# A change to a kernel

A Trainium2 kernel in Tile. Each change is traced through the code before it is run; then its result is given, and at the end why.

## The inputs

From the reference program:

~~~python
D_MODEL = 1024
BATCH = 1
SEQ = 2048
DEPTH = 2
DEC_BATCH = 8
DEC_SEQ = 8
PAST_LEN = 16384
PAGE_SIZE = 128
N_MIXERS = 2
N_A_LAYERS = (DEPTH + N_MIXERS - 1) // N_MIXERS
N_B_LAYERS = DEPTH // N_MIXERS
N_MEM = 256
X_WIDTH = D_MODEL // 4
X_HEADS = 4
X_HEAD_DIM = X_WIDTH // X_HEADS
GDN_WIDTH = 3 * D_MODEL // 4
GDN_DK = 128
GDN_DV = 128
GDN_HEADS = GDN_WIDTH // GDN_DV
QKV_WIDTH = GDN_HEADS * (2 * GDN_DK + GDN_DV)
GDN_CONV = 4
GDN_CHUNK = 64
SC_WIDTH = 3 * D_MODEL // 4
SC_CONV = 3
BRANCH_WIDTH = GDN_WIDTH + X_WIDTH
COLS_A = QKV_WIDTH + 2 * GDN_HEADS + BRANCH_WIDTH + X_WIDTH
COLS_B = 3 * SC_WIDTH + BRANCH_WIDTH + X_WIDTH
EPS = 1e-6
kernel_name = 'hybrid_gdn_shortconv_memxattn_step'
_drawn_inputs = setup_inputs
def setup_inputs(seed: int = 0) -> dict:
    key = jax.random.key(seed)
    ks = jax.random.split(key, 24)
    def nrm(k, shape, scale):
        return jax.random.normal(k, shape, jnp.float32) * scale
    dt = jnp.exp(jax.random.uniform(ks[11], (N_A_LAYERS, GDN_HEADS), jnp.float32,
                                    np.log(1e-3), np.log(1e-1)))
    return {
        'x_prompt': nrm(ks[0], (BATCH, SEQ, D_MODEL), 1.0),
        'x_sample': nrm(ks[1], (DEC_BATCH, DEC_SEQ, D_MODEL), 1.0),
        'mem_prompt': nrm(ks[2], (BATCH, N_MEM, D_MODEL), 1.0),
        'state_gdn': nrm(ks[3], (N_A_LAYERS, DEC_BATCH, GDN_HEADS, GDN_DK, GDN_DV), 0.05),
        'state_gdn_conv': nrm(ks[4], (N_A_LAYERS, DEC_BATCH, GDN_CONV - 1, QKV_WIDTH), 1.0),
        'state_sconv': nrm(ks[5], (N_B_LAYERS, DEC_BATCH, SC_CONV - 1, SC_WIDTH), 1.0),
        'cache_mem_k': nrm(ks[6], (DEPTH, DEC_BATCH, N_MEM, X_HEADS, X_HEAD_DIM), 1.0),
        'cache_mem_v': nrm(ks[7], (DEPTH, DEC_BATCH, N_MEM, X_HEADS, X_HEAD_DIM), 1.0),
        'norm_g': 1.0 + nrm(ks[8], (DEPTH, D_MODEL), 0.02),
        'w_in_a': nrm(ks[9], (N_A_LAYERS, D_MODEL, COLS_A), D_MODEL ** -0.5),
        'conv_w_a': nrm(ks[10], (N_A_LAYERS, GDN_CONV, QKV_WIDTH), GDN_CONV ** -0.5),
        'a_log': jnp.log(jax.random.uniform(ks[12], (N_A_LAYERS, GDN_HEADS), jnp.float32, 1.0, 16.0)),
        'dt_bias': dt + jnp.log(-jnp.expm1(-dt)),
        'o_norm_g': 1.0 + nrm(ks[13], (N_A_LAYERS, GDN_DV), 0.02),
        'w_in_b': nrm(ks[14], (N_B_LAYERS, D_MODEL, COLS_B), D_MODEL ** -0.5),
        'conv_w_b': nrm(ks[15], (N_B_LAYERS, SC_CONV, SC_WIDTH), SC_CONV ** -0.5),
        'mem_norm_g': 1.0 + nrm(ks[16], (D_MODEL,), 0.02),
        'w_mem_kv': nrm(ks[17], (DEPTH, D_MODEL, 2 * X_WIDTH), D_MODEL ** -0.5),
        'w_out': nrm(ks[18], (DEPTH, BRANCH_WIDTH, D_MODEL), BRANCH_WIDTH ** -0.5),
        'final_norm_g': 1.0 + nrm(ks[19], (D_MODEL,), 0.02),
    }
def setup_inputs(seed=0):
    import zlib
    import numpy as np
    out = dict(_drawn_inputs(seed))
    spreads = {}
    factors = {'o_norm_g': 3.9, 'mem_norm_g': 8.116, 'final_norm_g': 8.02, 'cache_mem_k': 3.434}
    for name, (base, spread) in spreads.items():
        noise = np.random.default_rng([zlib.crc32(name.encode()), seed]).standard_normal(out[name].shape)
        drawn = base * np.exp(spread * noise) if base else spread * noise
        out[name] = __import__('jax').numpy.asarray(drawn.astype(out[name].dtype))
    for name, factor in factors.items():
        out[name] = (out[name] * factor).astype(out[name].dtype)
    return out
~~~

## The kernel

This version passes the check below. Parts that the changes do not touch are left out, as marked.

~~~python
from contextlib import ExitStack, contextmanager
# ... lines 2 to 11 stand in the diff
AF = mybir.ActivationFunctionType
ALU = mybir.AluOpType
AX = mybir.AxisListType
PSUM = bass.MemoryType.PSUM
DRAM = bass.MemoryType.DRAM
P = 128
D = 1024
KB = 8
NT = 4
TOK = 512
NS = 64
# ... lines 23 to 33 left out
MS = 4096.0
GS = 64.0
ATN = 3
X1 = 20
# ... lines 38 to 42 left out
NSTR = 2
X_PRIO = (0, 0)
NSTR0 = 4
# ... lines 46 to 50 left out
NT0 = 4
EAGER = False
# ... lines 53 to 56 left out
class Flag:
    def __init__(self):
        self.on = False
        self.t = 0.0
    def ok(self):
        return self.on
class Credit:
    def __init__(self, fl, n):
        self.fl = fl
        self.n = n
        self.t = 0.0
    def get(self, k=1):
        while self.n < k or self.t > self.fl.cur.t:
            yield Need(self, k)
        self.n -= k
# ... lines 72 to 77 stand in the diff
    def ok(self):
        return self.credit.n >= self.k
    @property
    def t(self):
        return self.credit.t
class Job:
    def __init__(self, prio, gen, t, seq, name):
        self.prio, self.gen, self.t, self.seq, self.name = prio, gen, t, seq, name
        self.eng = None
        self.ready = t
        self.on = None
def where(g):
    while g.gi_yieldfrom is not None and hasattr(g.gi_yieldfrom, "gi_frame"):
# ... lines 91 to 93 left out
class Flow:
    def __init__(self):
        self.clk = {"PE": 0.0, "DVE": 0.0, "ACT": 0.0, "POOL": 0.0, "DMA": 0.0}
        self.jobs = []
        self.seq = 0
        self.cur = Job(0, None, 0.0, 0, "top")
    def op(self, eng, cost):
        j = self.cur
        t = j.t if j.eng in (None, eng) else j.t + HOPS[j.eng, eng] + EXTRA
        start = max(self.clk[eng], t)
        self.clk[eng] = j.t = start + cost
        j.eng = eng
# ... lines 106 to 116 left out
    def spawn(self, prio, gen, name=""):
        self.seq += 1
        done = Flag()
        j = Job(prio, self._wrap(gen, done), self.cur.t, self.seq, name)
        self.jobs.append(j)
        self.jobs.sort(key=lambda x: (x.prio, x.seq))
        return done
# ... lines 124 to 126 left out
    def set(self, flag, after=0.0):
        flag.on = True
        flag.t = self.cur.t + after
# ... lines 130 to 170 left out
class Eng:
    def __init__(self, fl, name, eng, in_psum):
        self._a = (fl, name, eng, in_psum)
    def __getattr__(self, fn):
        fl, name, eng, in_psum = self._a
        f = getattr(eng, fn)
        def cost(out, args, kw):
# ... lines 178 to 182 left out
            if name == "DVE":
                if fn == "tensor_reduce":
                    return 64.0 + 1.04 * count(args[0])
                half = all(x.dtype == F16 for x in aps)
                if fn in ("tensor_copy", "tensor_scalar"):
                    half = not any(in_psum(x) for x in aps)
# ... lines 189 to 209 left out
):
# ... lines 211 to 214 left out
    sp = ctx.enter_context(tc.tile_pool(name="sp", bufs=2))
    gp = ctx.enter_context(tc.tile_pool(name="gp", bufs=2))
    tp = ctx.enter_context(tc.tile_pool(name="tp", bufs=2))
# ... lines 218 to 220 left out
    ctx.enter_context(tc.manual_schedule(engines={ET.PE, ET.DVE, ET.Activation, ET.Pool, ET.SP}))
    fl = Flow()
    psum_names = set()
    def in_psum(ap):
        return ap.tensor.name in psum_names
    V = Eng(fl, "DVE", nc.vector, in_psum)
    A = Eng(fl, "ACT", nc.scalar, in_psum)
    G = Eng(fl, "POOL", nc.gpsimd, in_psum)
    def mm(out, lhsT, rhs, start=True, stop=True):
# ... lines 230 to 236 stand in the diff
        nc.tensor.transpose(out, in_, ident)
    def dma(out, in_):
# ... lines 239 to 247 left out
    def wait(*flags):
        for f in flags:
            if not f.on or f.t + HOP > fl.cur.t:
                yield f
    NPC, NTMP, NW = 12, 4, 8
    pc = Credit(fl, NPC)
    tmpc = Credit(fl, NTMP)
    srawc = Credit(fl, 2)
    wrawc = Credit(fl, 2)
    whlc = Credit(fl, NW)
    ppc = Credit(fl, 2)
    gc_ = Credit(fl, 4)
    Sc = Credit(fl, 2)
    bigc = Credit(fl, 4)
# ... lines 262 to 269 stand in the diff
    def const(shape, dt, name):
        return cp.tile(shape, dt, tag=name, name=name)
    def bc(ap, shape):
        return ap.to_broadcast(shape)
# ... lines 274 to 279 left out
    def pbank():
        return psum("pp", [P, TOK], 2, "psp")
    def gbank(name):
        return psum("g", [P, 4, P], 4, name)
    def sbank(name):
        return psum("S", [P, 4, P], 2, name)
    def piece(name, w=TOK):
        return sp.tile([P, w], F32, tag="pc", name=name, bufs=NPC)
    def tmp(name, w=TOK):
        return sp.tile([P, w], F32, tag="tmp", name=name, bufs=NTMP)
    def k1(name, dt=F32):
        return gp.tile([P, 2, P], dt, tag="k1", name=name, bufs=NK1)
    def k2(name, dt=F32):
        return gp.tile([P, 4, P], dt, tag="k2", name=name, bufs=NK2)
    def kq16(name):
        return gp.tile([P, 2, P], F16, tag="kq", name=name, bufs=NKQ)
    def kh(name, bufs=2):
        return gp.tile([P, P], F32, tag=name, name=name, bufs=bufs)
    def big(name):
        return bigp.tile([P, 2, KB, TOK], F16, tag="big", name=name)
    def tiny(tag, n=4, bufs=3):
        return tp.tile([P, n], F32, tag=tag, name=tag, bufs=bufs)
    def hs_tile(name):
        return sp.tile([P, 2, KB, NS], F16, tag="hs", name=name, bufs=1)
    def cols(x):
# ... lines 305 to 310 stand in the diff
    nc.gpsimd.memset(mhalf, -0.5)
    def load(ap, shape, name):
        t = const(shape, F32, name)
# ... lines 314 to 317 left out
    def pow2(am, n, sc_out, inv_out):
        m = tp.tile([P, n], F32, tag="p2m", name="p2m")
        V.tensor_scalar(m, am, 1e-30, None, op0=ALU.max)
        b = tp.tile([P, n], F32, tag="p2b", name="p2b")
# ... lines 322 to 330 stand in the diff
    V.tensor_reduce(gmx[:, 2:3], mg, axis=AX.X, op=ALU.max, apply_absolute_value=True)
# ... lines 332 to 338 stand in the diff
        return gs, ginv[:, i:i + 1]
    gs0, inv0 = gain(ng[:, 0], 0)
    gs1, inv1 = gain(ng[:, 1], 1)
    mgs, minv = gain(mg, 2)
    class W:
        def __init__(self, ap, inv_h, ncols=P):
            self.ap, self.inv_h, self.ncols = ap, inv_h, ncols
            self.ready = Flag()
        def free(self):
            whlc.put()
    def prep(w, raw, own=True):
        n = w.ncols
# ... lines 351 to 360 stand in the diff
            V.tensor_tensor(w.isc, w.inv, w.inv_h, op=ALU.mult)
        if n == P:
            w.t = wp.tile([P, 2, KB, n], F16, tag="whl", name="whl", bufs=NW)
        else:
            w.t = const([P, 2, KB, n], F16, "whl_s")
# ... lines 366 to 370 left out
        for i in range(2):
# ... lines 372 to 376 left out
            G.tensor_tensor(h1[:, cs], rf[:, cs], h0[:, cs], op=ALU.subtract)
# ... lines 378 to 381 left out
    class Mem:
        def __init__(self, u):
            self.u = u
            self.ncols = P
            self.ap = mem_d[:, :, u * P:(u + 1) * P]
            self.ready = Flag()
        def free(self):
            whlc.put()
    def mem_norm(w, raw):
        w.t = wp.tile([P, 2, KB, P], F16, tag="whl", name="hm", bufs=NW)
        def get_H():
# ... lines 393 to 404 left out
    def weights(ws):
# ... lines 406 to 409 left out
        if first:
# ... lines 411 to 417 left out
            yield from wait(*[fl.spawn(FP, one(w, room[:, i]), f"w{i}") for i, w in enumerate(first)])
# ... lines 419 to 427 left out
        for i, w in enumerate(ws):
# ... lines 429 to 432 left out
            if isinstance(w, Mem):
                yield from wait(fl.spawn(2, mem_norm(w, raw), "mem"))
# ... lines 435 to 451 left out
    for l, (Wl, att, at) in enumerate(((WA, ATT_A, MEM_A), (WB, ATT_B, MEM_B))):
# ... lines 453 to 467 left out
    def proj(ps, w, H, every=1):
# ... lines 469 to 475 left out
    def row_scale(X, flags, N, summer, tm, eager=False):
        tmpc, tmp = tm
        n = min(N, P)
        C = N // n
        yield from gc_.get()
        bank = gbank("rb").rearrange("p c f -> p (c f)")
# ... lines 482 to 536 left out
    def norm_split(X, flags, N, gs, get_H, summer=None, free=None, tm=None, nstr=NSTR, eager=False):
        tm = tm or (tmpc0, tmp0)
        tmpc, tmp = tm
        rb = yield from row_scale(X, flags, N, summer, tm, eager)
        H = yield from get_H()
        def strand(i):
            for k in range(i, KB, nstr):
                yield from tmpc.get()
                hs = tmp("nhs", N)
                V.scalar_tensor_tensor(hs, X[k], gs[:, k:k + 1], rb[:, :N], op0=ALU.mult, op1=ALU.mult)
                if free is not None:
                    free()
                yield
                A.activation(H[:, 0, k], hs, AF.Copy)
                yield
                (V if tm[0] is x1c and k % XV == 0 or tm[0] is not x1c and k % 2 == 0 else G).tensor_tensor(H[:, 1, k], hs, H[:, 0, k], op=ALU.subtract)
                tmpc.put()
                yield 0
        yield from wait(*[fl.spawn(fl.cur.prio, strand(i), "norm") for i in range(nstr)])
        gc_.put()
    H = [None] * (NT + 1)
    Hf = [Flag() for _ in range(NT + 1)]
    xuc = Credit(fl, 2)
    UN = TOK // 2
    xunits = [[Flag(), Flag()] for _ in range(NT)]
    def half(name, w=UN):
        return k1(name).rearrange("p z f -> p (z f)")[:, :w]
    def XSUM(t):
        return (None, None, None, None)[t]
    def x_unit(t, u):
# ... lines 567 to 572 stand in the diff
            f = Flag()
# ... lines 574 to 586 stand in the diff
    hs_cur = [None]
    def xs_norm():
        yield from wait(Hf[XS_AFTER])
        yield from pc.get()
# ... lines 591 to 593 left out
        def get_H():
            return hs_cur[0]
            yield
        yield from norm_split(cols(xs_t), None, NS, gs0, get_H)
        pc.put()
        H[NT] = hs_cur[0]
        fl.set(Hf[NT])
    QK = 2 * TARGET + 7 - 15
    KV = [None, None]
    kisc = [const([P, 2], F32, f"kisc{l}") for l in range(2)]
    visc = [const([P, 2], F32, f"visc{l}") for l in range(2)]
    def kv_proj(l):
# ... lines 606 to 631 left out
        for j in range(2):
# ... lines 633 to 644 left out
            w.free()
# ... lines 646 to 654 left out
        for m in hm:
            m.free()
# ... lines 657 to 663 stand in the diff
    sLh = const([P, P], F16, "sLh")
    negm = const([P, P], F16, "negm")
    masks = const([P, 6, P], F16, "masks")
    bd8 = const([P, P], F32, "bd8")
    negm8 = const([NS, NS], F16, "negm8")
    bsel = const([NS, SB], F32, "bsel")
    triU8 = const([NS, NS], F32, "triU8")
    def select(out, in_, pattern, op, base, cm):
        G.affine_select(out, in_, pattern=pattern, compare_op=op, fill=0.0, base=base, channel_multiplier=cm)
# ... lines 673 to 676 left out
        select(v, v, [[s, P // s], [0, s]], ALU.is_ge, s - 1, -1)
    def make_masks():
# ... lines 679 to 686 stand in the diff
        select(sLh, ones, [[-1, P]], ALU.is_gt, 0, 1)
        V.tensor_copy(triUh, triU)
# ... lines 689 to 692 left out
        prev = ident
        for li in range(6):
# ... lines 695 to 700 left out
            V.tensor_tensor(mk_d, cur, prev, op=ALU.subtract)
            V.scalar_tensor_tensor(masks[:, li], mk_d, 1.0 / MS, strict, op0=ALU.mult, op1=ALU.mult)
            prev = cur
# ... lines 704 to 710 left out
    cwa = const([P, 18, 4], F32, "cwa")
    cwb = const([P, 6, 3], F32, "cwb")
    og = const([P, 1], F32, "og")
    fg = const([P, KB], F32, "fg")
    al = const([P, HEADS], F32, "al")
    dtb = const([P, HEADS], F32, "dtb")
    sci = const([P, 6, SB, 2], F32, "sci")
    def small_loads():
# ... lines 719 to 721 left out
        yield until(landed + 3000.0)
        V.tensor_scalar(cwa, cwa, 0.5, None, op0=ALU.mult)
# ... lines 724 to 729 stand in the diff
    beta, g, eG, neG, eGl, eGlG = (tab(nm) for nm in ("beta", "g", "eG", "neG", "eGl", "eGlG"))
# ... lines 731 to 736 stand in the diff
        sample = t == NT
        c0, n_c = (0, 1) if sample else (1 + 4 * t, 4)
        F = n_c * HEADS
# ... lines 740 to 746 stand in the diff
        src = H[t]
        n = NS if sample else P
        for i in range(n_c):
# ... lines 750 to 753 left out
            for k in range(KB):
                mm(pb, src[:, 0, k, cs], WBA.t[:, :, k], start=k == 0, stop=False)
                mm(pb[:, 0], src[:, 1, k, cs], WBA.t[:, 0, k], start=False, stop=k == KB - 1)
            yield
            tb = tp.tile([P, 24], F32, tag="bat", name="bat")
# ... lines 759 to 763 left out
        sl = half("tabs")
# ... lines 765 to 775 left out
        V.tensor_tensor(za, za, z, op=ALU.min)
# ... lines 777 to 781 left out
        V.tensor_scalar(e1, e1, 1.0, None, op0=ALU.add)
        V.reciprocal(bt, e1)
        u1 = tmpt("u1")
        V.tensor_scalar(u1, y1, 1.0, None, op0=ALU.add)
# ... lines 786 to 792 left out
        V.tensor_tensor(l1, l1, um, op=ALU.mult)
        V.tensor_scalar(u1, u1, 1.0, None, op0=ALU.is_equal)
        V.tensor_tensor(l1, l1, u1, op=ALU.add)
        V.tensor_tensor(l1, l1, y1, op=ALU.mult)
        V.tensor_scalar(z, z, 0.0, None, op0=ALU.max)
        V.tensor_tensor(l1, l1, z, op=ALU.add)
        V.tensor_tensor(gt, l1, col(ea, n_c), op=ALU.mult)
# ... lines 800 to 812 left out
        ps = gbank("psG")
# ... lines 814 to 830 left out
        A.activation(eGl[:, tc_], Gt, AF.Exp)
        V.tensor_tensor(Gt, Gt, Gc, op=ALU.subtract)
# ... lines 833 to 839 stand in the diff
    x1s_sp = dp.tile([P, KB, NS], F32, tag="x1s", name="x1s_sp")
    mxbr = [const([P, NT + 1, KB], F32, f"mxbr{l}") for l in range(2)]
    br_ok = [[[Flag() for _ in range(KB)] for _ in range(NT + 1)] for _ in range(2)]
    wgsc = Credit(fl, 4)
    def finish_br(l, t, blk, br):
        V.tensor_reduce(mxbr[l][:, t, blk:blk + 1], br, axis=AX.X, op=ALU.max, apply_absolute_value=True)
        dma(br_sp[l][t, blk] if t < NT else brs_sp[l][:, blk], br)
        fl.set(br_ok[l][t][blk], 2500.0)
        (pc if t < NT else wgsc).put(1, 2500.0)
    def half_isc(w):
        hi = tp.tile([P, 1], F32, tag="hisc", name="hisc", bufs=4)
        V.tensor_scalar(hi, w.isc, 0.5, None, op0=ALU.mult)
        return hi
    def gate_evac(ps, hisc, wg, N):
        A.activation(wg, ps[:, :N], AF.Tanh, scale=hisc)
        yield
        V.scalar_tensor_tensor(wg, wg, 1.0, ps[:, :N], op0=ALU.add, op1=ALU.mult)
# ... lines 857 to 866 left out
        ps = pbank()
# ... lines 868 to 876 left out
    def attn_chunk(l, c, xq, sa, ov, wgs, need, last, t):
# ... lines 878 to 893 left out
        for a in range(2):
            mx = tiny("amx", 2, bufs=4)
# ... lines 896 to 899 left out
        bank = sbank("po")
        po = bank[:, 0:2].rearrange("p c (h f) -> p (c h) f", h=2)
        px = bank[:, 2:4]
        for a in range(2):
# ... lines 904 to 918 left out
            ph, pl = [gp.tile([P, 4, P], F16, tag="k1", name="apT", bufs=NK1) for _ in range(2)]
# ... lines 920 to 924 left out
            for p in range(2):
                hd = 2 * p + a
                ds = slice(hd * 64, hd * 64 + 64)
                for m in range(2):
                    vv = KV[l][1][:, :, m, ds]
                    mm(po[:, hd], ph[:, 2 * p + m], vv[:, 0], start=m == 0, stop=False)
                    mm(po[:, hd], ph[:, 2 * p + m], vv[:, 1], start=False, stop=False)
                    mm(po[:, hd], pl[:, 2 * p + m], vv[:, 0], start=False, stop=m == 1)
            Mc.put(2)
# ... lines 934 to 936 left out
        yield from xoc.get()
        xo = k1("axo").rearrange("p z (h f) -> p (z h) f", h=2)
        V.tensor_tensor(xo, po, bc(rs.rearrange("p (f o) -> p f o", o=1), [P, 4, 64]), op=ALU.mult)
        yield
        for p in range(2):
            tr(px[:, p], xo[:, 2 * p:2 * p + 2].rearrange("p a f -> p (a f)"), ident)
        xoc.put()
# ... lines 944 to 946 left out
        Sc.put()
        if last:
# ... lines 949 to 955 stand in the diff
            yield from use(w)
        yield from o4c.get()
        yield from gc_.get()
        sT = k2("sT").rearrange("p (z c) f -> p z (c f)", z=2)
        psT = gbank("psT").rearrange("p c f -> p (c f)").rearrange("p (m b q f) -> p m b q f", m=2, b=SB, q=2)
        qi, vs = ksv[:, 0:2], ksv[:, 2:2 + SB]
        ks = ksv[:, 2 + SB:].rearrange("p (b q) -> p b q", q=2)
        for q, w in enumerate(CK[l]):
# ... lines 964 to 971 left out
            w.free()
        xoc.put()
# ... lines 974 to 987 left out
        mx = tiny("smx", 2, bufs=2)
# ... lines 989 to 1048 left out
    def attn_group(l, ws, Hs, Hfs, kv_done):
# ... lines 1050 to 1065 left out
        xbd = gp.tile([P, 2, SB, 2, 16], F16, tag="k1", name="xbd", bufs=NK1)
# ... lines 1067 to 1093 left out
        for t in range(NT):
            yield from wait(Hfs[t])
            xq, need = [], [scaled]
            for p in range(2):
                yield from pc.get()
                xq.append(sp.tile([P, 2, TOK], F16, tag="pc", name="xq", bufs=NPC))
# ... lines 1100 to 1102 left out
                need.append(fl.spawn(4, evac(ps, xq[p]), "xq"))
            wgs = []
            for p in range(2):
                wg, d = yield from gate(ws[2 + p], hscs[p], Hs[t], TOK)
                wgs.append(wg)
                need.append(d)
            for c in range(4):
                prior = chunks[-ATN:1 - ATN]
                chunks.append(fl.spawn(2, attn_chunk(l, c, xq, sa, ov, wgs, need + prior + (chunks[-1:] if c == 3 else []), c == 3, t),
                                       "attn"))
            if (ATT_A, ATT_B)[l] == HEADS:
                bigc.put()
# ... lines 1115 to 1126 stand in the diff
                if prev is not None:
                    V.scalar_tensor_tensor(acc[:, :o], prev[:, j:], cw[:, j:j + 1], acc[:, :o], op0=ALU.mult, op1=ALU.add)
                yield 0
            V.tensor_copy(halo, ps[:, TOK - 3:])
            ppc.put()
            if t == NT - 1:
                V.tensor_scalar(gcp[:, blk], halo, w.isc, None, op0=ALU.mult)
        else:
            yield from srawc.get()
            raw = sp.tile([P, SB, 11], F32, tag="raws", name="raws", bufs=2)
            dma(raw[:, :, 0:3], gc_d[:, blk])
            A.activation(raw[:, :, 3:], ps[:, :NS].rearrange("p (b s) -> p b s", s=8), AF.Copy, scale=w.isc)
            ppc.put()
            yield 3000.0
            dma(gcs_o[:, blk], raw[:, :, 8:11])
            acc = sp.tile([P, SB, 8], F32, tag="caccs", name="caccs", bufs=2)
            tap = lambda j: raw[:, :, j:j + 8]
            A.activation(acc, tap(0), AF.Copy, scale=cwa[:, blk, 0:1])
            yield
            for j in range(1, 4):
                yield 0
                V.scalar_tensor_tensor(acc, tap(j), cwa[:, blk, j:j + 1], acc, op0=ALU.mult, op1=ALU.add)
            acc = acc.rearrange("p b s -> p (b s)")
        yield
        A.activation(dst, acc, AF.Tanh)
        yield
        V.scalar_tensor_tensor(dst, dst, 1.0, acc, op0=ALU.add, op1=ALU.mult)
        (tmpc if t < NT else srawc).put()
    def rows(x, n, C):
        return x[:n, :n].rearrange("p (o f) -> p o f", o=1).to_broadcast([n, C, n])
    class Item:
        def __init__(self, h, t, kt, qt, v):
            self.h, self.t, self.k, self.q, self.v = h, t, kt, qt, v
            self.C = C = 4 if t < NT else 1
            self.n = P if t < NT else NS
            self.hc = min(C, 2)
            self.nh = C // self.hc
            self.c0 = 1 + 4 * t if t < NT else 0
            self.cs = [slice(c * self.n, (c + 1) * self.n) for c in range(C)]
            for nm in ("kd", "vt", "aq", "u", "M", "dd"):
                setattr(self, nm, [None] * self.nh)
            for nm in ("M_ok", "kd_ok", "vt_ok", "aq_ok", "u_ok", "rinv_ok", "D_ok"):
                setattr(self, nm, [Flag() for _ in range(self.nh)])
            self.rq_ok = Flag()
# ... lines 1171 to 1173 left out
        n, hc, h = it.n, it.hc, it.h
# ... lines 1175 to 1194 left out
        n, hc, h, C, c0 = it.n, it.hc, it.h, it.C, it.c0
# ... lines 1196 to 1243 left out
        n, hc, h, C = it.n, it.hc, it.h, it.C
# ... lines 1245 to 1277 left out
    def wy_v(it, ready):
        n, hc, C = it.n, it.hc, it.C
# ... lines 1280 to 1282 left out
        pv = gbank("pv")
        for c in range(C):
            tr(pv[:n, c], it.v[:, it.cs[c]], ident)
        if it.t < NT:
            pc.put()
        yield
        for i in range(it.nh):
# ... lines 1290 to 1293 left out
            fl.set(it.vt_ok[i])
        gc_.put()
    def wy_inv(it, i):
        n, hc = it.n, it.hc
        lv = 6 if n == P else 3
        yield from wait(it.M_ok[i])
# ... lines 1300 to 1306 stand in the diff
            ms = kq16("ms")
            V.tensor_tensor(ms[:n, :hc, :n], M16[:n, :hc, :n], rows(masks[:, li], n, hc), op=ALU.mult)
            return ms
        yield from ulc.get()
        UL = gp.tile([P, 4, P], F16, tag="k1", name="ul", bufs=NK1)
# ... lines 1312 to 1315 left out
        pq = gbank("pq")
# ... lines 1317 to 1319 left out
        fl.cur.eng = "PE"
# ... lines 1321 to 1323 left out
        G.tensor_tensor(U[:, :hc, :n], idc, ms[:n, :hc, :n], op=ALU.subtract)
# ... lines 1325 to 1402 left out
    def scan(it, prev, tail_args):
        h = it.h
        yield from wait(*prev)
# ... lines 1406 to 1461 left out
    def head_tail(it, o4, sso, wg, ogh, gate_done):
# ... lines 1463 to 1477 left out
        for c in range(C):
            on = kh("on")
# ... lines 1480 to 1485 left out
        N = C * n
        src = po.rearrange("p c f -> p (c f)")[:, :N]
        V.scalar_tensor_tensor(wg, src, ogh, wg, op0=ALU.mult, op1=ALU.mult)
# ... lines 1489 to 1491 left out
    def scan_sample(it, kq, prev, tail_args):
        n, c, h = NS, 0, it.h
        yield from wait(*prev)
# ... lines 1495 to 1499 left out
        ps = sbank("psS")
# ... lines 1501 to 1533 left out
        for q in range(2):
            yield from tmpc.get()
            vm = tmp("vm")[:n].rearrange("p (b f) -> p b f", b=4)
            G.tensor_tensor(vm, vh[:n].rearrange("p (o f) -> p o f", o=1).to_broadcast([n, 4, P]),
                            bc(bsel[:, 4 * q:4 * q + 4].rearrange("p (b o) -> p b o", o=1), [n, 4, P]), op=ALU.mult)
# ... lines 1539 to 1550 left out
        for cr in (kdc, vtc, ddc, uc):
            cr.put()
        wrawc.put(1, 2500.0)
    items = []
    class Head:
# ... lines 1556 to 1561 stand in the diff
    def head_tile(hd, t):
        h, halo, cws = hd.h, hd.halo, hd.cws
        wk, wq, wv, wg_ = hd.ws
        yield from wait(Hf[t])
        if t < NT:
            yield from pc.get(3)
# ... lines 1568 to 1574 left out
        dn = []
        for i, (blk, w, dst) in enumerate(((6 + h, wk, kt_), (h, wq, qt_), (12 + h, wv, v_))):
            yield from use(w)
            yield from ppc.get()
            ps = pbank()
            yield from proj(ps[:, :TOK if t < NT else NS], w, H[t])
# ... lines 1581 to 1592 stand in the diff
                fl.spawn(3, chain(start, wy_k(it, dn[0])), "wy_k")
                for z in range(it.nh):
                    fl.spawn(1, wy_inv(it, z), f"inv{z}")
            elif i == 1:
                fl.spawn(3, chain(start, wy_q(it, dn[1])), "wy_q")
            else:
                fl.spawn(3, chain(start, wy_v(it, dn[2])), "wy_v")
        yield from use(wg_)
        if t == 0:
            with fl.aside():
                hd.hisc = half_isc(wg_)
                hd.ogh = tiny("ogh", 1)
                V.tensor_tensor(hd.ogh, og, hd.hisc, op=ALU.mult)
        wg, gd = yield from gate(wg_, hd.hisc, H[t], TOK if t < NT else NS)
        if t == NT:
            wg_.free()
        ta = (wg, hd.ogh, gd)
        prev = hd.prev if t < NT else []
        if h == HEADS - 1 and t < NT and ATT_A < HEADS:
            bigc.put()
        it.scan_done = fl.spawn(0, scan(it, prev, ta) if t < NT else scan_sample(it, kq, prev, ta), "scan")
        if t < NT:
            hd.prev = [it.scan_done]
        items.append(it)
# ... lines 1617 to 1619 left out
    scp = const([P, 6, 2], F32, "scp")
    scs = sci
    def mul_evac(ps, dst, scale):
# ... lines 1623 to 1629 stand in the diff
            raw = piece("raw")
            V.scalar_tensor_tensor(raw, psx, wx.isc, cg, op0=ALU.mult, op1=ALU.mult)
            ppc.put()
            x_free()
            yield
            yield from tmpc.get()
            acc = tmp("cacc")
# ... lines 1637 to 1642 stand in the diff
                if prev is not None:
                    V.scalar_tensor_tensor(acc[:, :o], prev[:, i:], cwb[:, j, i:i + 1], acc[:, :o], op0=ALU.mult, op1=ALU.add)
                yield 0
            pc.put()
        else:
            yield from srawc.get()
            raw = sp.tile([P, SB, 11], F32, tag="raws", name="raws", bufs=2)
            G.tensor_copy(raw[:, :, 0:2], sci[:, j])
            V.scalar_tensor_tensor(raw[:, :, 2:10], psx[:, :NS].rearrange("p (b s) -> p b s", s=8), wx.isc,
                                   cg.rearrange("p (b s) -> p b s", s=8), op0=ALU.mult, op1=ALU.mult)
            ppc.put()
            x_free()
            G.tensor_copy(scs[:, j], raw[:, :, 8:10])
            acc = sp.tile([P, SB, 8], F32, tag="caccs", name="caccs", bufs=2)
            tap = lambda i: raw[:, :, i:i + 8]
            yield
            A.activation(acc, tap(0), AF.Copy, scale=cwb[:, j, 0:1])
            yield
            for i in range(1, 3):
                V.scalar_tensor_tensor(acc, tap(i), cwb[:, j, i:i + 1], acc, op0=ALU.mult, op1=ALU.add)
                yield 0
            acc = acc.rearrange("p b s -> p (b s)")
        accs.append(acc)
    def sconv_out(j, t, psb, wb, hisc, wg, accs, need):
        yield from wait(need[0])
        acc = accs[0]
        N = acc.shape[1]
        V.scalar_tensor_tensor(acc, psb[:, :N], wb.isc, acc, op0=ALU.mult, op1=ALU.mult)
        ppc.put()
        yield from wait(need[1])
        V.scalar_tensor_tensor(wg[0], acc, hisc, wg[0], op0=ALU.mult, op1=ALU.mult)
        (tmpc if t < NT else srawc).put()
        yield 0
        finish_br(1, t, j, wg[0])
# ... lines 1677 to 1683 stand in the diff
            yield from use(wc)
            yield from ppc.get()
            ps = pbank()
            yield from proj(ps[:, :N], wc, H1[t])
            if t < NT:
                yield from tmpc.get()
                cg = tmp("cg")
                fr = tmpc.put
            else:
                cg = sp.tile([P, NS], F32, tag="vs", name="cgs", bufs=2)
                fr = lambda: None
            d = fl.spawn(2, mul_evac(ps[:, :N], cg, wc.isc), "cg")
            yield from use(wx)
            yield from ppc.get()
            ps = pbank()
            yield from proj(ps[:, :N], wx, H1[t])
            nh = None
# ... lines 1701 to 1707 stand in the diff
            ps = pbank()
            yield from proj(ps[:, :N], wb, H1[t])
            wgl = []
            gd = Flag()
            yield from use(wg_)
            if hisc is None:
                with fl.aside():
                    hisc = half_isc(wg_)
            fl.spawn(4, sconv_out(j, t, ps, wb, hisc, wgl, accs, (mixed, gd)), "sout")
            wg, d2 = yield from gate(wg_, hisc, H1[t], N)
            wgl.append(wg)
            fl.spawn(3, relay(d2, gd), "relay")
            if j == HEADS - 1 and t < NT and ATT_B < HEADS:
                bigc.put()
            if t == NT:
                for w in ws:
                    w.free()
    def relay(a, b):
        yield from wait(a)
# ... lines 1727 to 1736 stand in the diff
        if t < NT:
            yield from bigc.get()
            hl = big("hl")
        else:
            hl = hs_tile("hls")
            yield from pc.get()
# ... lines 1743 to 1745 left out
        def fetch(k):
            yield from tmpc.get()
            br = tmp("brl")
            pend.append((br, dma(br, br_sp[l][t, k])))
# ... lines 1750 to 1780 left out
    def out_group(l, src, src_s, consume):
# ... lines 1782 to 1786 left out
        for i, (t, cs) in enumerate(units):
            N = cs.stop - cs.start
            yield from wait(ready[l][t])
            fl.set(started[l][t])
            hl, inv = hl_of[l][t][0]
            if t == NT:
                yield from pc.get()
                xos = piece("xos").rearrange("p (k f) -> p k f", k=KB)
                landed = dma(xos, src_s)
            xt, fs = [], [Flag() for _ in range(KB)]
            isc8 = tp.tile([P, KB], F32, tag="isc8", name="isc8", bufs=2)
            fl.spawn(3, consume(t, cs, xt, fs), "norm")
            for k in range(KB):
# ... lines 1800 to 1803 left out
                if N == TOK:
                    yield from pc.get()
# ... lines 1806 to 1812 stand in the diff
                    xo = xos[:, k]
                xt.append(xo)
                yield from ppc.get()
                ps = pbank()
                yield from proj(ps[:, :N], w, hl[:, :, :, cs])
                if i + 1 == len(units):
                    w.free()
                def ev(ps=ps, xo=xo, k=k, t=t, N=N, isc8=isc8, landed=landed, fs=fs):
                    yield until(landed)
                    V.scalar_tensor_tensor(xo, ps[:, :N], isc8[:, k:k + 1], xo, op0=ALU.mult, op1=ALU.add)
                    ppc.put()
                    fl.set(fs[k])
# ... lines 1825 to 1828 left out
                fl.spawn(5, ev(), "xo")
            if t < NT and cs.stop == TOK:
                bigc.put()
            elif t == NT and l == 0:
                def st(fs=fs, xos=xos):
                    yield from wait(*fs)
# ... lines 1835 to 1839 left out
    def next_norm(t, cs, xt, fs):
        def get_H():
# ... lines 1842 to 1847 left out
        yield from norm_split(xt, fs, TOK if t < NT else NS, gs1, get_H, G, pc.put if t < NT else None)
        if t == NT:
            pc.put()
        fl.set(H1f[t])
    def final(t, cs, xt, fs):
        N = cs.stop - cs.start
        rb = yield from row_scale(xt, fs, N, G, (tmpc0, tmp0))
        for k in range(KB):
            yield from tmpc.get()
# ... lines 1857 to 1863 stand in the diff
        gc_.put()
        if t == NT:
            pc.put()
    kv_done = [Flag(), Flag()]
    def kv_job():
        for l in range(2):
            yield from kv_proj(l)
            fl.set(kv_done[l])
    def small():
        d = fl.spawn(3, small_loads(), "small")
        def masks_job():
# ... lines 1875 to 1877 left out
            fl.set(masks_done)
# ... lines 1879 to 1885 left out
    def main():
# ... lines 1887 to 1893 left out
        def store_gcp():
            yield from wait(heads[-1].prev[0])
# ... lines 1896 to 1935 left out
def _layout(i):
# ... lines 1937 to 1946 left out
    def rows(v):
        return np.broadcast_to(v[None, :], (P, v.shape[0]))
# ... lines 1949 to 1984 left out
def kernel(**inputs):
# ... lines 1986 to 1989 left out
    for name, a in _layout(inputs).items():
        arrays["in_" + name] = a
        args.append(nc.dram_tensor("in_" + name, a.shape, mybir.dt.from_np(a.dtype), kind="ExternalInput").ap())
    for name, shape in _OUTS:
        args.append(nc.dram_tensor("out_" + name, shape, F32, kind="ExternalOutput").ap())
# ... lines 1995 to 1998 left out
~~~

## The check

Each version is built for the chip and then run in the instruction-level simulator with its race detector on. The run must end, and the outputs must be finite and agree with the reference within bounds. A version can fail by a data race, a semaphore race, a deadlock, NaN or inf, wrong values, a read of memory that it has not written, or a refusal by the build. The simulator fills memory that was never written with NaN and refuses most reads of bytes that still belong to an earlier tile. Tile gives a tile its slot at its first write; tiles of one tag take their slots in the order in which the code first writes them, while other ready work may be reordered; a deadlock over slots is found when the kernel is built.

## Change 1, to the kernel above

~~~diff
--- before.py
+++ after.py
@@ -2,10 +2,11 @@
 import numpy as np
 import concourse.bass as bass
 import concourse.tile as tile
-from concourse import bass_isa, mybir
+from concourse import mybir
 from concourse._compat import with_exitstack
 from concourse.masks import make_identity
 F16 = mybir.dt.float16
+BF16 = mybir.dt.bfloat16
 F32 = mybir.dt.float32
 F32R = mybir.dt.float32r
 I32 = mybir.dt.int32
@@ -72,6 +73,16 @@
     def put(self, k=1, after=0.0):
         self.n += k
         self.t = self.fl.cur.t + after
+class Sub(Credit):
+    def __init__(self, fl, n, store):
+        super().__init__(fl, n)
+        self.store = store
+    def get(self, k=1):
+        yield from super().get(k)
+        yield from self.store.get(k)
+    def put(self, k=1, after=0.0):
+        super().put(k, after)
+        self.store.put(k, after)
 class Need:
     def __init__(self, credit, k):
         self.credit, self.k = credit, k
@@ -230,7 +241,7 @@
         n = 1
         for s in rhs.shape[1:]:
             n *= s
-        fl.op("PE", 3.0 + (max(n, 64) / 2.4 if rhs.dtype == F16 else max(n, 128) / 0.6))
+        fl.op("PE", 3.0 + (max(n, 64) / 2.4 if rhs.dtype in (F16, BF16) else max(n, 128) / 0.6))
         nc.tensor.matmul(out, lhsT=lhsT, rhs=rhs, start=start, stop=stop)
     def tr(out, in_, ident):
         fl.op("PE", 109.0)
@@ -262,8 +273,11 @@
     GDN = (6, 5, 3, 6, 6, 4)
     XO = 2
     NK1 = sum(GDN) + XO - NKO
-    kdc, vtc, uc, Mc, ddc, ulc = [Credit(fl, n) for n in GDN]
-    x1c = Credit(fl, X1)
+    k1c = Credit(fl, NK1)
+    kdc, vtc, uc, Mc, ddc, ulc = [Sub(fl, n, k1c) for n in GDN]
+    tabc = Sub(fl, 6, k1c)
+    xhc = Sub(fl, 2 * KB, k1c)
+    x1c = Credit(fl, 2 * (KB + NSTR0))
     NKQ = 14
     NK2 = 4
     o4c = Credit(fl, 2)
@@ -305,6 +319,8 @@
         return [x[:, k] for k in range(KB)]
     ident = const([P, P], F32, "ident")
     make_identity(nc, ident)
+    identb = const([P, P], BF16, "identb")
+    V.tensor_copy(identb, ident)
     ones = const([P, P], F32, "ones")
     nc.gpsimd.memset(ones, 1.0)
     mhalf = const([P, 8], F32, "mhalf")
@@ -322,9 +338,18 @@
         V.tensor_scalar(b.bitcast(I32), m.bitcast(I32), 0x7F800000, None, op0=ALU.bitwise_and)
         V.tensor_scalar(inv_out.bitcast(I32), b.bitcast(I32), -(TARGET << 23), None, op0=ALU.add)
         V.tensor_scalar(sc_out.bitcast(I32), inv_out.bitcast(I32), -1, 254 << 23, op0=ALU.mult, op1=ALU.add)
-    def absmax_all(src_col, n, name):
+    def absmax_bank(bank, src, n):
+        hi = src.bitcast(BF16)
+        for j in range(n):
+            mm(bank[:, j], bc(hi[:, 2 * j + 1:2 * j + 2], [P, P]), identb)
+    def absmax_all(src, n, name):
+        yield from gc_.get()
+        bank = gbank("pam")
+        absmax_bank(bank, src, n)
+        yield
         am = tp.tile([P, n], F32, tag="am", name=name)
-        G.partition_all_reduce(am, src_col, P, bass_isa.ReduceOp.absmax)
+        V.tensor_reduce(am, bank[:, :n], axis=AX.X, op=ALU.max)
+        gc_.put()
         return am
     gmx = const([P, 3], F32, "gmx")
     V.tensor_reduce(gmx[:, 0:2], ng, axis=AX.X, op=ALU.max, apply_absolute_value=True)
@@ -332,7 +357,11 @@
     V.tensor_scalar(gmx, gmx, 32.0, None, op0=ALU.mult)
     gsc = const([P, 3], F32, "gsc")
     ginv = const([P, 3], F32, "ginv")
-    pow2(absmax_all(gmx, 3, "gam"), 3, gsc, ginv)
+    gbk = gbank("pam")
+    absmax_bank(gbk, gmx, 3)
+    gam = const([P, 3], F32, "gam")
+    V.tensor_reduce(gam, gbk[:, :3], axis=AX.X, op=ALU.max)
+    pow2(gam, 3, gsc, ginv)
     def gain(g, i):
         gs = const([P, KB], F32, f"gain{i}")
         V.tensor_scalar(gs, g, gsc[:, i:i + 1], None, op0=ALU.mult)
@@ -351,10 +380,9 @@
         mx = tp.tile([P, 1], F32, tag="wmx", name="wmx", bufs=4)
         V.tensor_reduce(mx, raw, axis=AX.XY, op=ALU.max, apply_absolute_value=True)
         yield
-        am = absmax_all(mx, 1, "wam")
+        am = yield from absmax_all(mx, 1, "wam")
         sc = tp.tile([P, 1], F32, tag="wsc", name="wsc", bufs=4)
         w.inv = tp.tile([P, 1], F32, tag="winv", name="winv", bufs=9)
-        yield
         pow2(am, 1, sc, w.inv)
         if w.inv_h is not None:
             w.isc = tp.tile([P, 1], F32, tag="wisc", name="wisc", bufs=9)
@@ -567,6 +595,7 @@
         cs = slice(u * UN, (u + 1) * UN)
         xt, fs = [], []
         yield from xuc.get()
+        yield from k1c.get(KB + NSTR0)
         yield from x1c.get(KB)
         for k in range(KB):
             xk = half("xk")
@@ -574,13 +603,17 @@
             fl.set(f, until(dma(xk, x_d[t, :, k, cs])))
             xt.append(xk)
             fs.append(f)
+        def free():
+            x1c.put()
+            k1c.put()
         def get_H():
             if H[t] is None:
                 yield from bigc.get()
                 H[t] = big("ht")
             return H[t][:, :, :, cs]
-        yield from norm_split(xt, fs, UN, gs0, get_H, XSUM(t), x1c.put, (x1c, half), NSTR0 if t < NT0 else NSTR, EAGER and t < NT0)
+        yield from norm_split(xt, fs, UN, gs0, get_H, XSUM(t), free, (x1c, half), NSTR0 if t < NT0 else NSTR, EAGER and t < NT0)
         xuc.put()
+        k1c.put(NSTR0)
         fl.set(xunits[t][u])
         if xunits[t][0].on and xunits[t][1].on:
             fl.set(Hf[t])
@@ -657,7 +690,6 @@
         yield
         tmpc.put(1, dma(vp_o[l].rearrange("c p f -> p c f"), v_) - fl.cur.t)
     identh = const([P, P], F16, "identh")
-    identK = const([P, P], F32, "identK")
     identKh = const([P, P], F16, "identKh")
     triU = const([P, P], F32, "triU")
     triUh = const([P, P], F16, "triUh")
@@ -679,8 +711,7 @@
         yield from tmpc.get()
         strict_t = tmp("strict")
         V.tensor_copy(identh, ident)
-        V.tensor_scalar(identK, ident, MS, None, op0=ALU.mult)
-        V.tensor_copy(identKh, identK)
+        V.tensor_scalar(identKh, ident, MS, None, op0=ALU.mult)
         select(triU, ones, [[1, P]], ALU.is_ge, 0, -1)
         strict = strict_t[:, :P]
         select(strict, ones, [[1, P]], ALU.is_gt, 0, -1)
@@ -724,6 +755,7 @@
         A.activation(ea, al, AF.Exp)
         yield
         V.tensor_scalar(ea, ea, -1.0, None, op0=ALU.mult)
+        fl.set(small_ok)
     NC1 = NCHK + 1
     def tab(name):
         return const([P, NC1, HEADS], F32, name)
@@ -731,6 +763,7 @@
     ghl = const([P, 2, NC1, HEADS], F16, "ghl")
     eGls = const([P, HEADS, SB], F32, "eGls")
     masks_done = Flag()
+    small_ok = Flag()
     tab_ok = [Flag() for _ in range(NT + 1)]
     ea = const([P, HEADS], F32, "ea")
     def tables(t, small_done):
@@ -740,7 +773,7 @@
         tc_ = slice(c0, c0 + n_c)
         yield from wait(Hf[t])
         yield from use(WBA)
-        yield from x1c.get(2)
+        yield from tabc.get(2)
         ba = half("ba")[:, :n_c * 12].rearrange("p (c f) -> p c f", f=12)
         if sample:
             G.memset(ba, 0.0)
@@ -833,7 +866,7 @@
         yield
         A.activation(eGlG[:, tc_], Gt, AF.Exp)
         V.tensor_scalar(neG[:, tc_], eG[:, tc_], -1.0, None, op0=ALU.mult)
-        x1c.put(2)
+        tabc.put(2)
     br_sp = [dp.tile([NT, KB, P, TOK], F32, tag=f"br{l}", name=f"br_sp{l}") for l in range(2)]
     brs_sp = [dp.tile([P, KB, NS], F32, tag=f"brs{l}", name=f"brs_sp{l}") for l in range(2)]
     x1_sp = dp.tile([NT, P, KB, TOK], F32, tag="x1", name="x1_sp")
@@ -949,7 +982,7 @@
             for p in range(2):
                 yield 0
                 finish_br(l, t, 6 + p, wgs[p])
-    xoc = Credit(fl, XO)
+    xoc = Sub(fl, XO, k1c)
     def attn_sample(l, xbd, ksv, wgs, hscs, need):
         yield from wait(*need)
         for w in CK[l]:
@@ -1115,12 +1148,14 @@
         for w in ws:
             w.free()
     gcp = const([P, 18, 3], F32, "gcp")
-    def conv_silu(blk, ps, w, cw, t, prev, halo, dst):
+    def conv_silu(blk, ps, w, cw, t, prev, halo, dst, before):
         if t < NT:
             yield from tmpc.get()
             acc = tmp("cacc")
             A.activation(acc, ps, AF.Copy, scale=cw[:, 3:4])
             yield
+            if before is not None and not before.on:
+                yield before
             for j in (2, 1, 0):
                 o = 3 - j
                 V.scalar_tensor_tensor(acc[:, o:], ps[:, :TOK - o], cw[:, j:j + 1], acc[:, o:], op0=ALU.mult, op1=ALU.add)
@@ -1300,7 +1335,7 @@
         M = it.M[i]
         iH = identh[:n, :n]
         idc = rows(ident, n, hc)
-        idk = rows(identK, n, hc)
+        idk = rows(identKh, n, hc)
         M16 = kq16("M16")
         V.tensor_copy(M16[:n, :hc, :n], M[:n, :hc, :n])
         def mask(li):
@@ -1556,6 +1591,7 @@
         def __init__(self, h):
             self.h, self.ws = h, WA[1 + h]
             self.halo = [None, None, None]
+            self.conv = [None, None, None]
             self.cws = []
             self.prev = []
     heads = [Head(h) for h in range(HEADS)]
@@ -1581,12 +1617,15 @@
             if t == NT:
                 w.free()
             if t == 0:
+                if not small_ok.on:
+                    yield small_ok
                 cw = tp.tile([P, 4], F32, tag="cws", name="cws", bufs=6)
                 with fl.aside():
                     V.tensor_scalar(cw, cwa[:, blk], w.isc, None, op0=ALU.mult)
                 cws.append(cw)
             nh = tp.tile([P, 3], F32, tag="halo", name="halo", bufs=8)
-            dn.append(fl.spawn(2, conv_silu(blk, ps, w, cws[i], t, halo[i], nh, dst), f"conv{i}"))
+            dn.append(fl.spawn(2, conv_silu(blk, ps, w, cws[i], t, halo[i], nh, dst, hd.conv[i]), f"conv{i}"))
+            hd.conv[i] = dn[-1] if t < NT else None
             halo[i] = nh
             if i == 0:
                 fl.spawn(3, chain(start, wy_decay(it)), "decay")
@@ -1623,7 +1662,7 @@
         A.activation(dst, ps, AF.Copy, scale=scale)
         ppc.put()
         yield 0
-    def sconv_mix(j, t, cg, psx, wx, prev, nh, cg_done, x_free, accs):
+    def sconv_mix(j, t, cg, psx, wx, prev, nh, cg_done, x_free, accs, before):
         yield from wait(cg_done)
         if t < NT:
             yield from pc.get()
@@ -1637,6 +1676,8 @@
             A.activation(acc, raw, AF.Copy, scale=cwb[:, j, 2:3])
             G.tensor_copy(nh, raw[:, TOK - 2:])
             yield
+            if before is not None and not before.on:
+                yield before
             for i in (1, 0):
                 o = 2 - i
                 V.scalar_tensor_tensor(acc[:, o:], raw[:, :TOK - o], cwb[:, j, i:i + 1], acc[:, o:], op0=ALU.mult, op1=ALU.add)
@@ -1677,7 +1718,7 @@
     def sconv_group(j, ws):
         wc, wx, wb, wg_ = ws
         hisc = None
-        prev = None
+        prev = mixed = None
         for t in range(NT + 1):
             N = TOK if t < NT else NS
             yield from wait(H1f[t])
@@ -1701,7 +1742,7 @@
             if t < NT:
                 nh = scp[:, j] if t == NT - 1 else tp.tile([P, 2], F32, tag="halo2", name="halo2")
             accs = []
-            mixed = fl.spawn(3, sconv_mix(j, t, cg, ps, wx, prev, nh, d, fr, accs), "mix")
+            mixed = fl.spawn(3, sconv_mix(j, t, cg, ps, wx, prev, nh, d, fr, accs, mixed), "mix")
             prev = nh
             yield from use(wb)
             yield from ppc.get()
@@ -1727,10 +1768,10 @@
         fl.set(b)
     def hl_job(l, t, out):
         yield from wait(*br_ok[l][t])
-        am8 = absmax_all(mxbr[l][:, t], KB, "bam")
-        yield
-        am = tp.tile([P, 1], F32, tag="bam1", name="bam1")
-        V.tensor_reduce(am, am8, axis=AX.X, op=ALU.max)
+        mx = tp.tile([P, 1], F32, tag="bmx", name="bmx")
+        V.tensor_reduce(mx, mxbr[l][:, t], axis=AX.X, op=ALU.max)
+        yield
+        am = yield from absmax_all(mx, 1, "bam")
         sc = tp.tile([P, 1], F32, tag="bsc", name="bsc")
         inv = tp.tile([P, 1], F32, tag="binv", name="binv", bufs=4)
         pow2(am, 1, sc, inv)
@@ -1806,7 +1847,7 @@
                     xo = piece("xo")
                     landed = dma(xo, src[t, :, k])
                 elif t < NT:
-                    yield from x1c.get()
+                    yield from xhc.get()
                     xo = half("xo")
                     landed = dma(xo, src[t, :, k, cs])
                 else:
@@ -1857,7 +1898,7 @@
             yt = tmp("yt", N)
             V.scalar_tensor_tensor(yt, xt[k], fg[:, k:k + 1], rb[:, :N], op0=ALU.mult, op1=ALU.mult)
             if t < NT:
-                (pc if N == TOK else x1c).put()
+                (pc if N == TOK else xhc).put()
             yield
             dma((y_o[t] if t < NT else ys_o)[:, k, cs], yt)
             tmpc.put(1, 2500.0)
~~~

### Trace

1. The hunks in order.
- Imports: `bass_isa` dropped, `BF16` added.
- `Sub`: a credit that also draws on a shared store.
- `mm`: cost model only.
- `k1c` of `NK1` counts; six GDN credits, `tabc`, `xhc` and later `xoc` become `Sub`s; `x1c` becomes 24. Tag `k1`.
- `identb`: bf16 copy of `ident`.
- `absmax_bank`/`absmax_all`: matmuls into a tag `g` PSUM bank, then a VectorE max.
- Gains: `gbk`, `gam`.
- `prep`: `yield from absmax_all`.
- `x_unit`: takes 12 of `k1c`.
- `identK` removed; `identKh` written directly, read by `idk`.
- `small_ok`; `tables` on `tabc`.
- `before` in `conv_silu` and `sconv_mix`.
- `hl_job`: reduce first, new tag `bmx`.
- `out_group`/`final`: `xhc`.

2. Names. `absmax_all` is now a generator; both remaining callers use `yield from`, and the gain code calls `absmax_bank` directly. The only printed use of `bass_isa` is removed. `small_ok` is read inside `small_loads`, a generator run later from `small()`, so it is bound by then. `gbank` and `gc_` stand above line 305. Whether left-out lines name `identK` is not printed; the diff moves the declaration, both writes and the `idk` read.

3. Shapes of the new matmul. `gmx` is [128, 3] fp32; `bitcast(BF16)` gives [128, 6]. For j = 0, 1, 2 the columns are 1, 3, 5, at bytes 2, 6, 10. Bytes 2 and 3 of a little-endian word are the upper half, which is the value truncated to bf16. The Trainium skill, "SBUF — State Buffer", states that an operand must start at a multiple of its element size, and 2, 6, 10 are multiples of 2. `lhsT[p, m] = hi[p]` for all m, and `rhs = identb`, so `out[m, n] = sum_p hi[p] * I[p, n] = hi[n]`. Each output partition holds all 128 values in its row. Both operands are bf16 in SBUF, the output is fp32 PSUM of 128 columns. On a step of 0 along the free dimension of the stationary operand the Trainium skill does not say; this stays an open risk at build.

4. Accumulation bits. `mm` defaults to `start=True, stop=True`. Three matmuls write columns 0–127, 128–255, 256–383 of one bank. The Trainium skill, "PSUM — Partial Sum Buffer", states that a first-flagged matmul clears bits over the bank but leaves data in place. Nothing accumulates, so slice 0 survives the writes of slices 1 and 2. The reduce reads `gbk[:, :3]` or `bank[:, :1]`, exactly the slices written. VectorE reading one PSUM input is legal, and Tile orders it after the matmuls on the same tile.

5. Values. Is a plain `max` enough where `absmax` stood? `gmx` and `mx` come from reduces with `apply_absolute_value=True`, as does `mxbr` in `finish_br`; all are non-negative. `pow2` keeps only `0x7F800000`, the exponent. Truncation keeps all 8 exponent bits: 34.7 has exponent 5 and truncates to 34.5, exponent 5. Truncation is monotone, so the maximum of the truncated values has the exponent of the true maximum. The scales come out bit-identical. In `hl_job` the maximum over 8 columns and then 128 partitions equals the reverse order, and all 8 columns are written before `wait(*br_ok[l][t])` passes.

6. `identb` is written by `V.tensor_copy(identb, ident)` right after `make_identity`, ahead of the first matmul in trace order. `identKh` = 4096 × `ident`; 4096 is exact in fp16 (maximum 65504). `idk` now reads fp16 0 or 4096, the same numbers. The instruction that consumes `idk` is left out.

7. Tag `g` slots. `gbk` takes no `gc_` count. It is traced at top level before any job, and its last reader `V.tensor_reduce(gam, gbk[:, :3], ...)` depends only on the loads of `ng` and `mg` and on `identb`. The slot is released without waiting on any later tile. In `absmax_all` the bank is taken after `gc_.get()` and returned right after the reduce is traced, with one `yield` and no other credit in between. At most 4 `g` tiles are live in trace order, against `bufs` 4. Could `prep` starve on `gc_`? `norm_split` holds `gc_` through `get_H` and `bigc.get()`; for the units of `x_unit`, `xuc` limits that to 2. `bigc` has 4 counts, and the 4 tiles `H[0..3]` draw on it beside `weights`, which holds one during the first preps. The sample norm's `get_H` waits on nothing. The other holders are partly left out.

8. Short tags. `am` (2 bufs) is allocated after the `yield` and consumed by `pow2` with no `yield` between, since the old one is removed, so one is live at a time. `wmx` (4 bufs) now lives across `gc_.get()`; `bmx` (2 bufs) likewise. The number of concurrent `prep` jobs is set in left-out lines. A fifth `wmx` written while four wait would be a slot cycle only if five preps overlap; the printed lines do not show that.

9. `k1c` balance. `x_unit`: get 12; `free()` runs once per k, 8 times; `k1c.put(4)` closes it at 12. `x1c`: 8 for `xk`, plus at most `NSTR0` = 4 strand tiles per unit; two units need 24, which is the new count. The strands start after `row_scale`, whose use of `tmpc` is left out. `tables`: get 2, put 2. `out_group`/`final`: one get and one put per half tile, both on `xhc`; a unit needs 8 at once, and `xhc` has 16. `next_norm` frees with `pc.put`, unchanged.

10. `k1c` starvation. `NK1` = 30 + 2 − `NKO`; `NKO` is left out. With the old `X1` = 20 drawn from the same tag, `NK1` was at least 20. Two units need 24: below that, the second waits while the first, holding all 12 it needs, finishes and returns them. The store now caps the live credited `k1` tiles at `NK1`, tighter than the old separate counts. A cycle would need GDN jobs to fill the store, each wanting one more; `Sub.get` holds its own count while waiting. If `NKO` > 0 this is possible in principle, but earlier items free `kd`, `vt`, `dd`, `u` in the scan, and the printed lines give no such fill.

11. New flags. `small_ok` is set after `cwa` is halved, so `cw` reads the halved taps. `conv_silu` for t waits on t − 1, spawned earlier and holding its own `tmpc` or queued for it. Could conv t hold the last `tmpc` while t − 1 lacks one? `ppc` = 2 allows only two projections in flight, and two more lie between t − 1 and t of one block, so t − 1 has already passed `ppc.put()`. For `sconv_mix`, `psb` is freed only after `mixed`. The sample branches ignore `before`. These waits only add order.

12. Weighing. No printed line yields a certain fault. The riskiest new access is the reduce of `bank[:, :n]` after the broadcast matmul; `absmax_bank(bank, src, n)` writes exactly those slices, and the mask `0x7F800000` closes the precision question. Remaining possibilities, ranked: a refusal of the zero-step bf16 stationary operand, then a credit stall on `k1c` or `gc_`. The version is expected to pass.

Verdict before the run: it passes the check (chance of passing: 66 in 100).

### Result

The version passed the check. It also gave the right result on a Trainium2 chip.

## Why change 1 passed

A near version deadlocked:

~~~text
DeadlockException: Deadlock detected!
Tile nhs_1659 (needed by I-1660, InstTensorScalarPtr from kernel.py::202) is waiting for a slot of tag 'k1' of pool 'gp' (bufs=30); all of that tag's slots are held by M_1439, M_1442, dd_1272, dd_1281, dd_1334, kd_1169, kd_1172, kd_1335, kd_1338, nhs_1625, tabs_1500, ul_1472, ul_1482, vt_1587, vt_1590, xk_1101, xk_1103, xk_1105, xk_1107, xk_1109, xk_1111, xk_1113, xk_1638, xk_1640, xk_1642, xk_1644, xk_1646, xk_1648, xk_1650, xk_1652.
If the tiles on a line above must be live at the same time, raise bufs= for their tag or give some of them another tag.
  line 2008, in kernel: with tile.TileContext(nc) as tc:
~~~

From that version to this one (the hunks that bear on the fault; 11 others are left out):

~~~diff
--- before.py
+++ after.py
@@ -74,4 +74,14 @@
         self.n += k
         self.t = self.fl.cur.t + after
+class Sub(Credit):
+    def __init__(self, fl, n, store):
+        super().__init__(fl, n)
+        self.store = store
+    def get(self, k=1):
+        yield from super().get(k)
+        yield from self.store.get(k)
+    def put(self, k=1, after=0.0):
+        super().put(k, after)
+        self.store.put(k, after)
 class Need:
     def __init__(self, credit, k):
@@ -264,6 +274,9 @@
     XO = 2
     NK1 = sum(GDN) + XO - NKO
-    kdc, vtc, uc, Mc, ddc, ulc = [Credit(fl, n) for n in GDN]
-    x1c = Credit(fl, X1)
+    k1c = Credit(fl, NK1)
+    kdc, vtc, uc, Mc, ddc, ulc = [Sub(fl, n, k1c) for n in GDN]
+    tabc = Sub(fl, 6, k1c)
+    xhc = Sub(fl, 2 * KB, k1c)
+    x1c = Credit(fl, 2 * (KB + NSTR0))
     NKQ = 14
     NK2 = 4
@@ -583,4 +596,5 @@
         xt, fs = [], []
         yield from xuc.get()
+        yield from k1c.get(KB + NSTR0)
         yield from x1c.get(KB)
         for k in range(KB):
@@ -590,4 +604,7 @@
             xt.append(xk)
             fs.append(f)
+        def free():
+            x1c.put()
+            k1c.put()
         def get_H():
             if H[t] is None:
@@ -595,6 +612,7 @@
                 H[t] = big("ht")
             return H[t][:, :, :, cs]
-        yield from norm_split(xt, fs, UN, gs0, get_H, XSUM(t), x1c.put, (x1c, half), NSTR0 if t < NT0 else NSTR, EAGER and t < NT0)
+        yield from norm_split(xt, fs, UN, gs0, get_H, XSUM(t), free, (x1c, half), NSTR0 if t < NT0 else NSTR, EAGER and t < NT0)
         xuc.put()
+        k1c.put(NSTR0)
         fl.set(xunits[t][u])
         if xunits[t][0].on and xunits[t][1].on:
@@ -754,5 +774,5 @@
         yield from wait(Hf[t])
         yield from use(WBA)
-        yield from x1c.get(2)
+        yield from tabc.get(2)
         ba = half("ba")[:, :n_c * 12].rearrange("p (c f) -> p c f", f=12)
         if sample:
@@ -847,5 +867,5 @@
         A.activation(eGlG[:, tc_], Gt, AF.Exp)
         V.tensor_scalar(neG[:, tc_], eG[:, tc_], -1.0, None, op0=ALU.mult)
-        x1c.put(2)
+        tabc.put(2)
     br_sp = [dp.tile([NT, KB, P, TOK], F32, tag=f"br{l}", name=f"br_sp{l}") for l in range(2)]
     brs_sp = [dp.tile([P, KB, NS], F32, tag=f"brs{l}", name=f"brs_sp{l}") for l in range(2)]
@@ -963,5 +983,5 @@
                 yield 0
                 finish_br(l, t, 6 + p, wgs[p])
-    xoc = Credit(fl, XO)
+    xoc = Sub(fl, XO, k1c)
     def attn_sample(l, xbd, ksv, wgs, hscs, need):
         yield from wait(*need)
@@ -1820,5 +1848,5 @@
                     landed = dma(xo, src[t, :, k])
                 elif t < NT:
-                    yield from x1c.get()
+                    yield from xhc.get()
                     xo = half("xo")
                     landed = dma(xo, src[t, :, k, cs])
@@ -1871,5 +1899,5 @@
             V.scalar_tensor_tensor(yt, xt[k], fg[:, k:k + 1], rb[:, :N], op0=ALU.mult, op1=ALU.mult)
             if t < NT:
-                (pc if N == TOK else x1c).put()
+                (pc if N == TOK else xhc).put()
             yield
             dma((y_o[t] if t < NT else ys_o)[:, k, cs], yt)
~~~

The easiest place to break is tag `k1`. The new `absmax_all` changes when jobs are traced, and many credits draw on one set of `NK1` slots. The rule comes from the code and the message: live tiles of a tag may not exceed its `bufs`, here 30.

In the near version, as in the kernel before the change, the credits were separate: `sum(GDN)` = 30, `XO` = 2, `X1` = 20, so 52 counts against 30 slots. No printed line capped the sum; the earlier kernel was likely protected by its trace order alone. The message shows the overrun: 15 `xk`, `nhs_1625`, `tabs_1500` and 13 GDN tiles (2 `M`, 3 `dd`, 4 `kd`, 2 `ul`, 2 `vt`) hold all 30 while `nhs_1659` waits. The `xk` tiles are freed only by the strands that write `nhs`.

`k1c = Credit(fl, NK1)` with `Sub` caps the credited tiles at 30. `yield from k1c.get(KB + NSTR0)` reserves 8 + 4 = 12 slots before `x_unit` loads anything, so a unit holding its `xk` tiles has room for its `nhs` tiles. Two units take 24 and leave 6, so 13 GDN tiles cannot be live beside them. The `small_ok` and `before` waits add order only; a version with `k1c` but without them is not run.

The trace in hindsight. Steps 9 and 10 decided it: the 12-count reservation and the cap at `NK1`. A false inference, step 10: "With the old `X1` = 20 drawn from the same tag, `NK1` was at least 20" assumes credits bound the slots; they summed to 52 against 30. The message gives `bufs=30`, so `NKO` = 2 and two units' 24 fit. The passes in the simulator and on the chip settle the zero-step operand of step 3, and the build settles the stalls on `k1c`, `gc_` and `wmx`. Steps 2, 6, 7, 8, 9 and 10 rested partly on left-out lines; step 11's claim about `ppc` does not follow, since conv t − 1 can hold one count while the projections between pass through the other.

To carry over. When a change shifts the trace order in a kernel where several credit counters draw on one pool tag, add the counters up against the tag's `bufs`. Check that a job holding tiles of that tag has reserved the further tiles it needs in order to release them.
